# A change to a kernel

A Trainium2 kernel in raw Bass. Each change is traced through the code before it is run; then its result is given, and at the end why.

## The inputs

From the reference program:

~~~python
D_MODEL = 1024
BATCH = 1
SEQ = 256
DEPTH = 2
CHUNK = 64
Q_BLOCK = 128
HEAD_DIM = 64
A_HEADS = 8
A_KV_HEADS = 2
A_WINDOW = 128
A_WINDOW_CHUNKS = A_WINDOW // CHUNK
B_HEADS = 8
FORGET_BIAS_INIT = 2.0
C_HEADS = D_MODEL // (2 * HEAD_DIM)
A_Q = A_HEADS * HEAD_DIM
A_KV = A_KV_HEADS * HEAD_DIM
B_W = B_HEADS * HEAD_DIM
EVEN_IN = A_Q + 2 * A_KV + 3 * B_W + B_HEADS
EVEN_MIX = A_Q + B_W
C_QK = 2 * C_HEADS * HEAD_DIM
C_V = C_HEADS * 2 * HEAD_DIM
ODD_IN = 2 * C_QK + C_V
D_FF = 2816
N_EXPERTS = 8
TOP_K = 2
D_FF_EXPERT = 3584
MOE_BLOCK = 256
N_EVEN = (DEPTH + 1) // 2
N_ODD = DEPTH // 2
ALPHA = (2.0 * DEPTH) ** 0.25
BETA = (8.0 * DEPTH) ** -0.25
LN_EPS = 1e-5
RMS_EPS = 1e-5
NEG_INF = -1e30
kernel_name = "hybrid_swa_fox_diffattn_moe_deepnorm"
_drawn_inputs = setup_inputs
def setup_inputs(seed: int = 0) -> dict:
    key = jax.random.key(seed)
    ks = iter(jax.random.split(key, 32))
    def nrm(shape, scale):
        return scale * jax.random.normal(next(ks), shape, jnp.float32)
    D = D_MODEL
    return {
        "x": nrm((BATCH, SEQ, D), 1.0),
        "e_w_in": nrm((N_EVEN, D, EVEN_IN), D ** -0.5),
        "e_b_forget": FORGET_BIAS_INIT + nrm((N_EVEN, B_HEADS), 0.1),
        "e_sinks": nrm((N_EVEN, A_HEADS), 0.5),
        "e_w_out": nrm((N_EVEN, EVEN_MIX, D), BETA * EVEN_MIX ** -0.5),
        "e_ln1_g": 1.0 + nrm((N_EVEN, D), 0.02),
        "e_ln1_b": nrm((N_EVEN, D), 0.02),
        "e_w_gate": nrm((N_EVEN, D, D_FF), D ** -0.5),
        "e_w_up": nrm((N_EVEN, D, D_FF), D ** -0.5),
        "e_w_down": nrm((N_EVEN, D_FF, D), BETA * D_FF ** -0.5),
        "e_ln2_g": 1.0 + nrm((N_EVEN, D), 0.02),
        "e_ln2_b": nrm((N_EVEN, D), 0.02),
        "o_w_in": nrm((N_ODD, D, ODD_IN), D ** -0.5),
        "o_lambda_q1": nrm((N_ODD, HEAD_DIM), 0.1),
        "o_lambda_k1": nrm((N_ODD, HEAD_DIM), 0.1),
        "o_lambda_q2": nrm((N_ODD, HEAD_DIM), 0.1),
        "o_lambda_k2": nrm((N_ODD, HEAD_DIM), 0.1),
        "o_subln_g": 1.0 + nrm((N_ODD, 2 * HEAD_DIM), 0.02),
        "o_w_out": nrm((N_ODD, C_V, D), BETA * C_V ** -0.5),
        "o_ln1_g": 1.0 + nrm((N_ODD, D), 0.02),
        "o_ln1_b": nrm((N_ODD, D), 0.02),
        "o_w_router": nrm((N_ODD, D, N_EXPERTS), D ** -0.5),
        "o_w_gate": nrm((N_ODD, N_EXPERTS, D, D_FF_EXPERT), D ** -0.5),
        "o_w_up": nrm((N_ODD, N_EXPERTS, D, D_FF_EXPERT), D ** -0.5),
        "o_w_down": nrm((N_ODD, N_EXPERTS, D_FF_EXPERT, D), BETA * D_FF_EXPERT ** -0.5),
        "o_ln2_g": 1.0 + nrm((N_ODD, D), 0.02),
        "o_ln2_b": nrm((N_ODD, D), 0.02),
    }
def setup_inputs(seed=0):
    import zlib
    import numpy as np
    out = dict(_drawn_inputs(seed))
    spreads = {}
    factors = {'e_b_forget': 64.0,
     'e_sinks': 8.0,
     'o_lambda_q1': 3.264,
     'o_lambda_k1': 5.007,
     'o_lambda_q2': 3.233,
     'o_lambda_k2': 4.407,
     'o_subln_g': 7.521,
     'o_ln2_g': 7.793,
     'o_ln2_b': 7.844}
    for name, (base, spread) in spreads.items():
        noise = np.random.default_rng([zlib.crc32(name.encode()), seed]).standard_normal(out[name].shape)
        drawn = base * np.exp(spread * noise) if base else spread * noise
        out[name] = __import__('jax').numpy.asarray(drawn.astype(out[name].dtype))
    for name, factor in factors.items():
        out[name] = (out[name] * factor).astype(out[name].dtype)
    return out
~~~

## The kernel

This version passes the check below. Parts that the changes do not touch are left out, as marked.

~~~python
from contextlib import ExitStack
import numpy as np
import concourse.bass as bass
from concourse import mybir
ALU = mybir.AluOpType
ACT = mybir.ActivationFunctionType
AX_X = mybir.AxisListType.X
F32 = mybir.dt.float32
F32R = mybir.dt.float32r
I32 = mybir.dt.int32
P = 128
D = 1024
TOK = 256
TB = TOK // P
# ... lines 15 to 21 left out
D_FFE = 3584
# ... lines 23 to 28 left out
EC = D_FFE // 512
# ... lines 30 to 35 left out
PER_EXP = 6 * EC
SPLIT_AHEAD = 3
N_MOE = N_EXP * PER_EXP
# ... lines 39 to 41 left out
assert N_DENSE % DENSE_SLOTS == 0 and PER_EXP % SLOTS == 0
assert N_DENSE % SPLIT_AHEAD == 0 and PER_EXP % SPLIT_AHEAD == 0
FFN_ORDER = []
for _c in range(FC):
    FFN_ORDER += [("gate", _c), ("up", _c)] + ([("down", _c - 1)] if _c else [])
FFN_ORDER.append(("down", FC - 1))
# ... lines 48 to 56 stand in the diff
GROUPS = [("A", 0, 0), ("A", 1, 0), ("B", 0, 0), ("B", 1, 0),
          ("C", 0, 0), ("C", 1, 0), ("C", 0, 1), ("C", 1, 1)]
TR_BEFORE = [0]
for _kind, _qblk, _map in GROUPS:
    TR_BEFORE.append(TR_BEFORE[-1] + (2 * (_qblk + 1) if _kind != "C" or _map == 1 else 0))
# ... lines 62 to 64 left out
def hidden_after(what, c):
    if what == "up" and c in (0, FC - 1):
        return c
    if what == "down" and c + 1 < FC - 1:
# ... lines 69 to 74 left out
        return k % DENSE_SLOTS, k // DENSE_SLOTS + 1
    return moe_slot(k - N_DENSE)
def moe_slot(m):
    s = (m + DENSE_SLOTS) % SLOTS
# ... lines 79 to 85 stand in the diff
    with ExitStack() as ctx:
        def sb(name, shape, dt=F32):
            return ctx.enter_context(nc.sbuf_tensor(name, shape, dt))
        def sem(name):
            return ctx.enter_context(nc.semaphore(name))
# ... lines 91 to 94 left out
        acc = sb("acc", [P, TB, D])
        xt = sb("xt", [P, KT, 2, TOK], F32R)
        xth, xtl = xt[:, :, 0, :], xt[:, :, 1, :]
        hth = sb("hth", [P, 512], F32R)
        htl = sb("htl", [P, 512], F32R)
        htmp = sb("htmp", [P, 512])
# ... lines 101 to 103 left out
        ohot_t = sb("ohot_t", [P, TOK], F32R)
# ... lines 105 to 123 left out
        cum_rows = nc.dram_tensor("cum_rows", (8, TOK), F32, kind="Internal").ap()
# ... lines 125 to 129 left out
        x_rows = nc.dram_tensor("x_rows", (TOK, D), F32, kind="Internal").ap()
        extra = raw[:, DENSE_SLOTS * UNIT:]
        qa = extra[:, 0:1024].rearrange("p (b t) -> p b t", t=TOK)
        ka = extra[:, 1024:1536].rearrange("p (b t) -> p b t", t=TOK)
        qb = extra[:, 1536:2560].rearrange("p (b t) -> p b t", t=TOK)
        kb = extra[:, 2560:3584].rearrange("p (b t) -> p b t", t=TOK)
        ve = extra[:, 3584:4864].rearrange("p (t n) -> p t n", t=TB)
        fz = extra[:, 5376:5520].rearrange("p (i n) -> p i n", n=16)
        qo = extra[:, 0:2048].rearrange("p (b t) -> p b t", t=TOK)
        ko = extra[:, 2048:4096].rearrange("p (b t) -> p b t", t=TOK)
        vo = extra[:, 4096:6144].rearrange("p (t n) -> p t n", t=TB)
        S = [extra[:, 6144 + 2048 * i:8192 + 2048 * i].rearrange("p (h n) -> p h n", h=8) for i in range(2)]
        spare = biasb[:, :, :].rearrange("p h n -> p (h n)")
        xg = spare[:, 2048:3072]
# ... lines 144 to 146 left out
        def hidden(c):
            if c < FC - 1:
                return [t[:, :].rearrange("p (k n) -> p k n", k=2) for t in (hth, htl)]
            return xth[:, 0:2, :], xtl[:, 0:2, :]
        cum_t = biasb[0:8, 0, 0:TOK]
# ... lines 152 to 155 left out
        gate_sum = htmp[:, :].rearrange("p (k n) -> p k n", k=2)
        up_sum = work[:, 256:768].rearrange("p (k n) -> p k n", k=2)
        picked = [spare[:, D * i:D * i + D] for i in range(3)] + [y]
        xo = raw[:, (LAST_SLOT + 1) * UNIT:(LAST_SLOT + 2) * UNIT].rearrange("p (t n) -> p t n", t=TB)
        bias = work[:, 0:B_END]
        xt_plain = [spare[:, 2048 - D * tb:3072 - D * tb].rearrange("p (k n) -> p k n", k=KT) for tb in range(TB)]
        lam_in = extra[:, 5520:5712].rearrange("p (i n) -> p i n", n=DH)
        lam_in2 = biasb[:, 0, 0:DH]
        ohot = work[:, 1024:1280].rearrange("p (t s) -> p t s", t=TB)
# ... lines 165 to 177 stand in the diff
            return ps[5 + nn][:, :].rearrange("p (k n) -> p k n", k=4)
        rt = [spare[:, 16 * i:16 * i + 16].rearrange("p (t n) -> p t n", t=TB) for i in range(16)]
        r1 = [spare[:, 256 + 2 * i:258 + 2 * i] for i in range(9)]
        ident = con[:, C_ID:C_ID + 128]
# ... lines 182 to 185 left out
        ps = [ctx.enter_context(nc.psum_tensor(f"ps{i}", [P, 512], F32)) for i in range(8)]
# ... lines 187 to 257 left out
        g0_ps = sem("first_gather_parts_in_psum")
        g0_hi = sem("first_gather_parts_hi_ready")
        flag_rdy = sem("flag_ready")
        m_silu = sem("expert_silu")
        m_h = sem("expert_hidden")
# ... lines 263 to 268 stand in the diff
        pick_in = sem("picked_rows_in")
        zeros_rdy = sem("zeros_ready")
        slots_zero = sem("x_slots_zeroed")
        x_to_rdy = sem("x_slot_rows_known")
        x_put = sem("x_put_to_slots")
# ... lines 274 to 328 left out
        def _(sp):
# ... lines 330 to 334 left out
            sp.dma_start(x[:, 1, :], x_in[0, P:TOK, :]).then_inc(x_here[1], 16)
# ... lines 336 to 354 left out
            with sp.Fori(0, N_EXP - 1) as e:
                for j in range(PER_EXP):
# ... lines 357 to 359 left out
                    sp.wait_ge(lo_rdy, e * PER_EXP + (N_DENSE + j + 1))
                    load(w_moe[e * PER_EXP + (SLOTS + j)], moe_slot(SLOTS + j)[0])
            for m in range(SLOTS + (N_EXP - 1) * PER_EXP, N_MOE):
                if m == SLOTS + (N_EXP - 1) * PER_EXP + 4:
# ... lines 364 to 375 left out
            with sp.If(more > 0):
# ... lines 377 to 379 left out
                with sp.Fori(N_EXP, 2 * N_EXP - 1) as e:
                    for j in range(PER_EXP):
                        sp.wait_ge(lo_rdy, e * PER_EXP + (N_DENSE + j + 1))
                        load(w_moe[(e - N_EXP) * PER_EXP + (SLOTS + j)], moe_slot(SLOTS + j)[0])
                for m in range(SLOTS + (N_EXP - 1) * PER_EXP, N_PASS1):
# ... lines 385 to 391 left out
        def _(pool):
            pool.wait_ge(q0_hi, 1)
            pool.tensor_tensor(wlo[:, 0, 0:UNIT // 4], raw[:, 0:UNIT // 4], whi[:, 0, 0:UNIT // 4].bitcast(F32),
                               ALU.subtract).then_inc(q0_lo, 1)
# ... lines 396 to 416 left out
            def gather_rows(n):
                pool.wait_ge(ix_rdy, n - (N_EXP - 1))
                pool.wait_ge(ga_ps, n)
                pool.indirect_dma_start(out=xg, out_offset=None, in_=x_rows[:, :],
                                        in_offset=bass.IndirectOffsetOnAxis(ap=slot_tok[:, 0:1], axis=0),
                                        bounds_check=TOK - 1, oob_is_err=False).then_inc(ga_in, 16)
# ... lines 423 to 425 left out
            for tb in range(TB):
                pool.wait_ge(src_rdy, 7 + tb)
                pool.tensor_copy(acc[:, tb, :].rearrange("p (q k r) -> p q k r", q=4, k=KT),
# ... lines 429 to 431 left out
            for i in range(2 * TB):
                pool.indirect_dma_start(out=x_slots[:, :],
                                        out_offset=bass.IndirectOffsetOnAxis(ap=x_to[:, i:i + 1], axis=0),
                                        in_=acc[:, i // 2, :], in_offset=None,
                                        bounds_check=N_EXP * P - 1, oob_is_err=False).then_inc(x_put, 16)
            pool.wait_ge(x_put, 16 * 2 * TB)
            for n in range(1, N_EXP):
                pool.wait_ge(ga_ps, n)
                for q in range(4):
# ... lines 441 to 446 stand in the diff
            for i in range(2 * TB):
                pool.indirect_dma_start(out=picked[i], out_offset=None, in_=y_rows[:, :],
                                        in_offset=bass.IndirectOffsetOnAxis(ap=pick_row[:, i:i + 1], axis=0),
                                        bounds_check=N_EXP * P - 1, oob_is_err=False).then_inc(pick_in, 16)
# ... lines 451 to 463 left out
        def _(pe):
# ... lines 465 to 472 left out
            def turn(t, tiles=range(4), wait=True):
                src = acc if t in (1, 4) else x
# ... lines 475 to 498 left out
            def to_rows(k, bank, t=None, blocks=range(2)):
                h, l = as_cols(whi, k), as_cols(wlo, k)
                for b in blocks:
                    for kt in range(KT):
# ... lines 503 to 505 left out
                        r = three(ps[bank][:, b * TOK:(b + 1) * TOK], h[:, kt, c], l[:, kt, c],
                                  xth[:, kt, :], xtl[:, kt, :], kt == 0, kt == KT - 1)
                return r
            def to_rows_wide(k, bank, t=None):
                h, l = as_cols(whi, k), as_cols(wlo, k)
                for b in range(2):
                    for kt in range(KT):
# ... lines 513 to 516 left out
                        r = mm(ps[bank + b][:, 0:TOK], l[:, kt, c], xth[:, kt, :], start=False, stop=kt == KT - 1)
# ... lines 518 to 530 left out
            def to_cols(k, bank, n, blocks=range(TB)):
                h, l = as_cols(whi, k), as_cols(wlo, k)
                for tb in blocks:
                    for kt in range(KT):
# ... lines 535 to 539 left out
                        r = three(ps[bank][:, tb * 256:tb * 256 + n], xth[:, kt, t], xtl[:, kt, t],
                                  h[:, kt, 0:n], l[:, kt, 0:n], kt == 0, kt == KT - 1)
                return r
            def to_halves(k, second, seen, i):
                h, l = as_half(whi, k), as_half(wlo, k)
                for tb in range(TB):
# ... lines 546 to 548 left out
                    for n in range(4):
                        kt = 4 * second + n
                        r = three(ps[4 + tb][:, :], xth[:, kt, t], xtl[:, kt, t], h[:, n, :], l[:, n, :],
# ... lines 552 to 603 left out
            def cumulate():
# ... lines 605 to 608 left out
                o = ps[7][0:8, 0:TOK]
                mm(o[:, 0:P], logf[:, 0, :], tri, start=True, stop=True)
                mm(o[:, P:TOK], logf[:, 0, :], ones, start=True, stop=False)
                mm(o[:, P:TOK], logf[:, 1, :], tri, start=False, stop=True).then_inc(cum_ps, 1)
# ... lines 613 to 713 left out
            def down(c, tb, k):
# ... lines 715 to 727 left out
            for i, (what, c) in enumerate(FFN_ORDER):
# ... lines 729 to 742 left out
                else:
                    if c:
                        pe.wait_ge(f_gate if what == "gate" else f_up, c)
# ... lines 746 to 822 left out
            def scatter(n, tb):
# ... lines 824 to 826 left out
                for nn in range(2):
# ... lines 828 to 831 left out
                    mm(bank[:, :], ohot_t[:, tb * P:(tb + 1) * P], out_half(xth, nn), start=True, stop=False)
                    mm(bank[:, :], ohot_t[:, tb * P:(tb + 1) * P], out_half(xtl, nn),
                       start=False, stop=True).then_inc(sc_ps, 1)
            def scatter_last(n, nn):
# ... lines 836 to 843 left out
                for tb in range(TB):
                    mm(ps[TAIL_BANKS[2 * nn + tb]][:, :], ohot_t[:, tb * P:(tb + 1) * P], out_half(xth, nn),
# ... lines 846 to 848 left out
                for tb in range(TB):
                    mm(ps[TAIL_BANKS[2 * nn + tb]][:, :], ohot_t[:, tb * P:(tb + 1) * P], out_half(xtl, nn),
                       start=False, stop=True).then_inc(tail_ps, 1)
            def expert(e, last=False, again=False):
                def hidden_t(c):
                    pe.wait_ge(m_h, e * EC + (c + 1))
                    if c == 0 and again:
                        pe.wait_ge(sc_acc, e * 4 - (4 * N_EXP - 4))
                    for i in range(4):
                        r = pe.transpose(ps[4][:, i * P:(i + 1) * P], htmp[:, i * P:(i + 1) * P], ident)
                    r.then_inc(m_tr, 1)
                def down(c, half, j, r2, n):
                    hh, hl = expert_hidden(c, 2 * half + r2)
                    cc = slice(n * 512, n * 512 + 512)
                    return three(ps[5 + n][:, :], hh, hl, as_rows(whi, j)[:, r2, cc], as_rows(wlo, j)[:, r2, cc],
                                 c == 0 and half == 0 and r2 == 0, c == EC - 1 and half == 1 and r2 == 1)
                for j, (what, c, half) in enumerate(EXP_ORDER):
# ... lines 866 to 870 left out
                    pe.wait_ge(lo_rdy, e * PER_EXP + (N_DENSE + j + 1))
                    if what == "down":
                        if half == 0:
                            pe.wait_ge(m_lo, e * EC + (c + 1))
                        if c == 0 and half == 0:
                            pe.wait_ge(ye_rdy, e * 2 + 1)
                        if last and j == PER_EXP - 2:
                            for r2 in range(2):
                                r = down(c, 0, j, r2, 0)
                        elif last and j == PER_EXP - 1:
                            for r2 in range(2):
                                r = down(c, 1, j, r2, 0)
                            r.then_inc(y_half, 1)
                            for r2 in range(2):
                                r = down(c, 0, j - 1, r2, 1)
                            scatter_last(N_EXP, 0)
                            for r2 in range(2):
                                r = down(c, 1, j, r2, 1)
                        else:
                            for i in range(4):
                                r = down(c, half, j, i // 2, i % 2)
                    else:
                        bank = ps[(0 if what == "gate" else 2) + c % 2]
                        h, l = as_half(whi, j), as_half(wlo, j)
                        for i in range(4):
                            kt = 4 * half + i
                            r = three(bank[:, :], xth[:, kt, 0:P], xtl[:, kt, 0:P], h[:, i, :], l[:, i, :],
                                      kt == 0, kt == KT - 1)
                    r.then_inc(w_used, 1)
                    if j == 1 and again:
                        scatter(e, 0)
                    if j == 3 and again:
                        scatter(e, 1)
                    if j == 5 and (last or again):
                        if again:
                            pe.wait_ge(sc_acc, e * 4 - (4 * N_EXP - 3))
                        else:
                            pe.wait_ge(oh_rdy, 2)
                        for tb in range(TB):
                            r = pe.transpose(ps[7][:, tb * P:(tb + 1) * P], ohot[:, tb, :], ident)
                        r.then_inc(oht_ps, 1)
# ... lines 912 to 920 stand in the diff
            first_gather()
            with pe.Fori(0, N_EXP - 1) as e:
                expert(e)
            expert(N_EXP - 1, True)
# ... lines 925 to 927 left out
            with pe.If(more > 0):
# ... lines 929 to 931 left out
                with pe.Fori(N_EXP, 2 * N_EXP) as e:
                    expert(e, again=True)
# ... lines 934 to 938 left out
        def _(act):
            A = act.activation
            def hi(wait, used, j, slot):
# ... lines 942 to 944 left out
                A(unit(whi, j), raw[:, slot * UNIT:(slot + 1) * UNIT], ACT.Copy).then_inc(hi_rdy, 1)
# ... lines 946 to 951 left out
            def turned(t, tiles=range(4)):
                for i in tiles:
                    tb, half, bank = tile_of(t, i)
                    act.wait_ge(xt_ps, 4 * t + i + 1)
                    A(xt_plain[tb][:, 4 * half:4 * half + 4, :] if t == 5 else
                      xth[:, 4 * half:4 * half + 4, tb * P:(tb + 1) * P],
                      ps[bank][:, :].rearrange("p (k n) -> p k n", k=4), ACT.Copy,
# ... lines 959 to 966 left out
            def norm_root(n, tb):
                st = stats[:, tb, :]
                act.wait_ge(mean_rdy, 2 * n + tb + 1)
                link(A(spare[:, 1024:2048], acc[:, tb, :], ACT.Square, bias=st[:, 3:4], accum_out=st[:, 4:5]))
# ... lines 971 to 991 left out
            def probs_out(g):
# ... lines 993 to 997 left out
                for half in range(2):
                    for kt in range(GROUPS[g][1] + 1):
# ... lines 1000 to 1002 left out
                        A(PT[g][:, kt, half * 512:(half + 1) * 512], ps[prob_banks(g)[n % 2]][:, :],
                          ACT.Copy).then_inc(pt_ev, 1)
# ... lines 1005 to 1019 left out
            def evac_values(o, i, pair):
                for tb in range(TB):
# ... lines 1022 to 1025 left out
                    A(o[:, tb, :], ps[4 + tb][:, :], ACT.Copy).then_inc(in_ev, 1)
            def evac_even(i):
# ... lines 1028 to 1033 left out
                if i == 0:
                    A(ve[:, :, 0:A_KV], b[:, :, 0:A_KV], ACT.Copy)
                    r = A(fz[:, 0, :].rearrange("p (t n) -> p t n", t=TB), b[:, :, A_KV:A_KV + 8], ACT.Copy)
                elif i < 3:
                    for s in range(2):
                        blk = 2 * (i - 1) + s
                        r = A(qa[:, blk, :], b[:, s, :], ACT.Copy, scale=con[:, C_QS + blk:C_QS + blk + 1])
                elif i == 3:
                    A(ka[:, 0, :], b[:, 0, :], ACT.Copy)
                    A(ka[0:64, 1, :], b[64:128, 0, :], ACT.Copy)
                    r = A(ka[64:128, 1, :], b[0:64, 0, :], ACT.Copy)
                elif i < 6:
                    r = A(qb[:, 2 * (i - 4):2 * (i - 4) + 2, :], b, ACT.Copy, scale=DH ** -0.5)
                else:
                    r = A(kb[:, 2 * (i - 6):2 * (i - 6) + 2, :], b, ACT.Copy)
                r.then_inc(in_ev, 1)
            def evac_odd(i):
# ... lines 1051 to 1058 left out
                if i % 4 < 2:
                    for s in range(2):
                        r = A(qo[:, blk + s, :], b[:, s, :], ACT.Copy,
                              scale=con[:, C_QS + (blk + s) % 4:C_QS + (blk + s) % 4 + 1])
                else:
                    r = A(ko[:, blk:blk + 2, :], b, ACT.Copy)
# ... lines 1065 to 1067 left out
            A(lam[:, 0:1], con[:, 0:1], ACT.Copy)
            act.wait_ge(first_in, 16)
            A(whi[:, 0, 0:UNIT // 4], raw[:, 0:UNIT // 4], ACT.Copy).then_inc(q0_hi, 1)
            turned(0, (0,))
            A(whi[:, 0, UNIT // 4:UNIT // 2], raw[:, UNIT // 4:UNIT // 2], ACT.Copy).then_inc(q1_hi, 1)
            turned(0, (1,))
            act.wait_ge(loaded[0], 16)
            A(whi[:, 0, UNIT // 2:UNIT], raw[:, UNIT // 2:UNIT], ACT.Copy).then_inc(hi_rdy, 1)
            turned(0, (2, 3))
            act.wait_ge(second_in, 16)
            A(whi[:, 1, 0:UNIT // 2], raw[:, UNIT:UNIT + UNIT // 2], ACT.Copy).then_inc(second_hi, 1)
            act.wait_ge(loaded[1], 16)
            A(whi[:, 1, UNIT // 2:UNIT], raw[:, UNIT + UNIT // 2:2 * UNIT], ACT.Copy).then_inc(hi_rdy, 1)
            split(2)
            act.wait_ge(table_in, 16)
            for k in range(N_DENSE):
# ... lines 1084 to 1089 left out
                if K_FFN <= k < K_IN_O:
                    what, c = FFN_ORDER[k - K_FFN]
                    if what == "gate":
# ... lines 1093 to 1095 left out
                        for b in range(2):
                            A(gate_sum[:, b, :], ps[b][:, TOK:], ACT.Copy).then_inc(f_part, 1)
                        act.wait_ge(f_gate, c + 1)
                        A(htmp[:, :], htmp[:, :], ACT.Silu).then_inc(f_silu, 1)
                    if what == "up":
# ... lines 1101 to 1103 left out
                        for b in range(2):
                            A(up_sum[:, b, :], ps[2 + b][:, TOK:], ACT.Copy).then_inc(f_part, 1)
                    n = hidden_after(what, c)
                    if n is not None:
# ... lines 1108 to 1111 left out
                        A(hidden(n)[0], gate_sum, ACT.Copy).then_inc(f_hi, 1)
# ... lines 1113 to 1116 left out
                if k == 3:
                    act.wait_ge(cum_ps, 2)
                    A(cum_t, ps[7][0:8, 0:TOK], ACT.Copy).then_inc(cum_rdy, 1)
# ... lines 1120 to 1137 left out
                if k == K_OUT_O - 1:
                    for tb in range(TB):
                        if tb == 1:
                            act.wait_ge(o_ps, VALUE_ORDER.index(7) + 1)
                            for h, o in enumerate(heads_in_psum(1)):
                                r = A(spare[:, (8 + h) * P:(9 + h) * P], o, ACT.Square, accum_out=var[:, 1, h:h + 1])
# ... lines 1144 to 1147 left out
                        for h in range(4, 8):
                            r = A(acc[:, tb, h * P:(h + 1) * P], heads_in_psum(tb)[h], ACT.Copy,
# ... lines 1150 to 1153 left out
            act.wait_ge(top_v, 1)
            A(r1[3], r1[2], ACT.Exp).then_inc(top_s, 1)
            def gathered(n):
                for q in range(2):
# ... lines 1158 to 1175 stand in the diff
                            act.wait_ge(y_half, 1)
                            A(out_half(xth, 0), out_bank(0), ACT.Copy).then_inc(ye_rdy, 1)
                        act.wait_ge(w_used, e * PER_EXP + (N_DENSE + j + 1))
                        if not (last or again):
                            act.wait_ge(y_out, e * 16 + 16)
                        for nn in range(1 if last else 0, 2):
                            A(out_half(xth, nn) if last or again else y[:, nn * 512:(nn + 1) * 512].rearrange(
                                "p (k n) -> p k n", k=4), out_bank(nn), ACT.Copy).then_inc(ye_rdy, 1)
                    if j == 6 and last:
                        A(acc[:, :, :], x[:, :, :], ACT.Copy, scale=ALPHA).then_inc(acc_rdy, 1)
                    if j < PER_EXP - 3 or not last:
                        hi(e * (16 * (PER_EXP // SLOTS)) + 16 * n, e * PER_EXP + (N_DENSE + j + 1), j, s)
                    if j == 6 and (last or again):
# ... lines 1189 to 1197 stand in the diff
                        A(stats[:, 1, 5:6], eps[:, 0:1], ACT.Sqrt)
            for q in range(4):
                if q < 3:
                    act.wait_ge(g0_ps, q + 1)
                else:
                    act.wait_ge(ga_ps, 1)
                r = A(xth[:, 2 * q:2 * q + 2, 0:P], part_bank(q)[:, 0:2 * P].rearrange("p (k n) -> p k n", k=2), ACT.Copy)
# ... lines 1205 to 1207 left out
            A(stats[:, 1, 5:6], eps[:, 0:1], ACT.Silu)
# ... lines 1209 to 1214 left out
            with act.If(more > 0):
# ... lines 1216 to 1218 left out
                A(stats[:, 1, 5:6], eps[:, 0:1], ACT.Silu)
                gathered(N_EXP)
                with act.Fori(N_EXP, 2 * N_EXP) as e:
                    expert(e, again=True)
# ... lines 1223 to 1228 left out
        def _(dve):
# ... lines 1230 to 1234 left out
            def lo(count, j, slot):
                dve.wait_ge(hi_rdy, count)
                dve.tensor_tensor(unit(wlo, j), raw[:, slot * UNIT:(slot + 1) * UNIT],
                                  unit(whi, j).bitcast(F32), ALU.subtract).then_inc(lo_rdy, 1)
# ... lines 1239 to 1243 left out
            def turned(t, tiles=range(4)):
                for i in tiles:
# ... lines 1246 to 1249 left out
                    if t == 4:
                        dve.scalar_tensor_tensor(out=xtl[part], in0=plain, scalar=sub_g[:, 0:1],
                                                 in1=xth[part].bitcast(F32), op0=ALU.mult,
                                                 op1=ALU.subtract).then_inc(xtl_rdy, 1)
                    else:
                        dve.tensor_tensor(xtl[part], plain, xth[part].bitcast(F32), ALU.subtract).then_inc(xtl_rdy, 1)
            def score_max(g):
# ... lines 1257 to 1263 left out
                for i, h in enumerate(SCORE_ORDER):
                    dve.wait_ge(s_ps, 4 * g + i // 2 + 1)
                    bank, c0 = score_at(h)
                    dve.tensor_tensor_reduce(
# ... lines 1268 to 1271 left out
                        op0=ALU.subtract if kind == "B" else ALU.add, op1=ALU.max,
# ... lines 1273 to 1280 left out
            def head_out(g):
# ... lines 1282 to 1289 left out
                o = acc[:, qblk, (0 if kind == "A" else 512):(512 if kind == "A" else 1024)]
# ... lines 1291 to 1308 left out
            def head_norm(qblk):
                if qblk == 0:
                    for half, bank in enumerate(OUT_BANKS[6]):
                        if half == 0:
                            dve.wait_ge(o_left, 1)
                        else:
                            dve.wait_ge(o_ps, VALUE_ORDER.index(6) + 1)
                        link(dve.tensor_copy(spare[:, half * 512:(half + 1) * 512], ps[bank][:, :]))
                        for h in range(4 * half, 4 * half + 4):
                            r = dve.tensor_tensor_reduce(out=spare[:, (16 + h) * P:(17 + h) * P], in0=heads_in_psum(0)[h],
                                                         in1=spare[:, h * P:(h + 1) * P], scale=1.0, scalar=0.0,
# ... lines 1320 to 1324 left out
            def head_norm_end(qblk):
# ... lines 1326 to 1329 left out
                dve.tensor_tensor(acc[:, qblk, 0:512].rearrange("p (h n) -> p h n", h=4),
# ... lines 1331 to 1389 left out
            dve.memset(htmp[:, 0:P], 0.0).then_inc(zeroed, 1)
# ... lines 1391 to 1408 left out
            for k in range(N_DENSE):
# ... lines 1410 to 1415 left out
                if K_FFN <= k < K_IN_O:
                    what, c = FFN_ORDER[k - K_FFN]
                    if what != "down":
                        n0, o, done = (0, gate_sum, f_gate) if what == "gate" else (2, up_sum, f_up)
                        for b in range(2):
                            dve.wait_ge(f_part, 4 * c + n0 + b + 1)
                            r = dve.tensor_tensor(o[:, b, :], ps[n0 + b][:, 0:TOK], o[:, b, :], ALU.add)
                        r.then_inc(done, 1)
                    if what == "up":
# ... lines 1425 to 1428 left out
                    if n is not None:
                        h, l = hidden(n)
                        dve.wait_ge(f_hi, n + 1)
                        dve.tensor_tensor(l, gate_sum, h.bitcast(F32), ALU.subtract).then_inc(f_lo, 1)
# ... lines 1433 to 1436 left out
                if k == 5:
                    dve.wait_ge(cum_in, 16)
                    for h in range(8):
                        for b in range(TB):
                            c = slice(P * b, P * b + P * (b + 1))
                            r = dve.scalar_tensor_tensor(
                                out=biasb[:, h, c], in0=cum_all[:, h, 0:P * (b + 1)],
                                scalar=cumtok[:, b, h:h + 1], in1=bias[:, B_B + P * b:B_B + P * b + P * (b + 1)],
                                op0=ALU.subtract, op1=ALU.subtract)
                    r.then_inc(bb_rdy, 1)
                    dve.wait_ge(bb_rdy, 1)
                if k == 0:
                    dve.wait_ge(small_in, 5 * 16)
                    link(dve.tensor_scalar(snk[:, 1, :], snk[:, 0, :], -1.0, None, ALU.mult))
                    link(dve.tensor_tensor_reduce(out=htmp[:, 0:DH], in0=lam_in[:, 0, :], in1=lam_in[:, 1, :], scale=1.0,
                                                  scalar=0.0, op0=ALU.mult, op1=ALU.add, accum_out=lam[:, 0:1]))
                    dve.tensor_tensor_reduce(out=htmp[:, DH:2 * DH], in0=lam_in[:, 2, :], in1=lam_in2, scale=1.0,
# ... lines 1454 to 1460 left out
                if k == 1:
                    dve.wait_ge(lam_s, 1)
                    link(dve.tensor_tensor(lam[:, 2:3], lam[:, 1:2], lam[:, 0:1], ALU.subtract))
# ... lines 1464 to 1469 left out
                    link(dve.tensor_tensor(fz[:, 5, :], fz[:, 2, :], fz[:, 5, :], ALU.subtract))
# ... lines 1471 to 1474 left out
                if k == 1:
# ... lines 1476 to 1479 left out
                    dve.tensor_tensor(logf[:, :, :], fz[:, 8, :].rearrange("p (t n) -> p t n", t=TB),
                                      fz[:, 7, :].rearrange("p (t n) -> p t n", t=TB), ALU.subtract).then_inc(fg_v, 1)
# ... lines 1482 to 1495 left out
            def second_unit_lo(part):
# ... lines 1497 to 1499 left out
                return dve.tensor_tensor(unit(wlo, j)[:, c], raw[:, s * UNIT:(s + 1) * UNIT][:, c],
                                         unit(whi, j)[:, c].bitcast(F32), ALU.subtract)
# ... lines 1502 to 1521 left out
            dve.tensor_tensor(r1[2], lg2[:, :, 1], lg2[:, :, 0], ALU.subtract).then_inc(top_v, 1)
# ... lines 1523 to 1528 left out
            def slot_rows():
# ... lines 1530 to 1532 left out
                link(dve.tensor_tensor(oh2, chosen, oh1, ALU.subtract))
# ... lines 1534 to 1538 left out
            def expert_out_lo(n, last):
                for nn in range(2):
                    dve.wait_ge(ye_rdy, 2 * n + (nn + 2))
                    r = dve.tensor_tensor(out_half(xtl, nn), out_bank(nn), out_half(xth, nn).bitcast(F32), ALU.subtract)
                    if nn == 1:
                        r.then_inc(yl_rdy, 1)
                    elif last:
# ... lines 1546 to 1551 left out
            def gathered(n):
                dve.wait_ge(ga_hi, n + 1)
                for q in range(2):
                    part = (slice(None), slice(4 * q, 4 * q + 4), slice(0, P))
                    r = dve.tensor_tensor(xtl[part], ps[1 + 2 * q][:, :].rearrange("p (k n) -> p k n", k=4),
                                          xth[part].bitcast(F32), ALU.subtract)
                    r.then_inc(ga_left if q == 0 else ga_lo, 1)
            def rows_turned(n, half):
                if half == 0:
                    dve.wait_ge(ga_in, n * 64)
                else:
                    dve.wait_ge(m_h, n * EC - 1)
# ... lines 1564 to 1567 left out
            def scattered(n, tb):
                for nn in range(2):
                    i = 2 * tb + nn
                    o = acc[:, tb, nn * 512:(nn + 1) * 512]
# ... lines 1572 to 1574 left out
                                             op0=ALU.mult, op1=ALU.add).then_inc(sc_acc, 1)
            def scattered_last(n, nn):
                for tb in range(TB):
                    o = acc[:, tb, nn * 512:(nn + 1) * 512]
                    dve.wait_ge(tail_ps, 4 * (n // N_EXP - 1) + 2 * nn + tb + 1)
# ... lines 1580 to 1590 stand in the diff
            def picked_sum(i):
                if i == 0:
                    dve.wait_ge(pick_in, 16 * 2 * TB)
                o = acc[:, i // 2, :]
                link(dve.scalar_tensor_tensor(out=o, in0=picked[i], scalar=pick_gate[:, i:i + 1], in1=o,
                                              op0=ALU.mult, op1=ALU.add))
            def expert(e, last=False, again=False):
                for j, (what, c, half) in enumerate(EXP_ORDER):
                    if last and j in ROWS_AT:
                        gates_and_rows(ROWS_AT.index(j))
                    if last and j in PICK_AT:
                        picked_sum(PICK_AT.index(j))
                    if j == 1 and again:
                        scattered(e, 0)
# ... lines 1605 to 1619 stand in the diff
                        one_hot(e, e)
                    if j == 6 and again:
                        dve.wait_ge(oht_ps, e - (N_EXP - 2))
                        one_hot(e + 1, e + 1)
# ... lines 1624 to 1630 stand in the diff
            for q in range(4):
                if q < 3:
                    dve.wait_ge(g0_hi, q + 1)
                else:
                    dve.wait_ge(ga_hi, 1)
                part = (slice(None), slice(2 * q, 2 * q + 2), slice(0, P))
                r = dve.tensor_tensor(xtl[part], part_bank(q)[:, 0:2 * P].rearrange("p (k n) -> p k n", k=2),
                                      xth[part].bitcast(F32), ALU.subtract)
# ... lines 1639 to 1679 left out
            def last_norm(n):
# ... lines 1681 to 1684 left out
                for tb in range(TB):
                    dve.wait_ge(mean_rdy, 2 * n + tb + 1)
                    r = dve.scalar_tensor_tensor(out=xo[:, tb, :], in0=acc[:, tb, :], scalar=stats[:, tb, 3:4],
# ... lines 1688 to 1702 left out
            with dve.If(more > 0):
# ... lines 1704 to 1711 left out
                with dve.Fori(N_EXP, 2 * N_EXP) as e:
                    expert(e, again=True)
# ... lines 1714 to 1718 left out
def constants():
# ... lines 1720 to 1729 left out
    c[:, C_TOK:C_TOK + TB] = np.arange(TOK).reshape(TB, P).T
    t, s = np.arange(TOK)[:, None], np.arange(TOK)[None, :]
# ... lines 1732 to 1734 left out
    for at, valid in ok.items():
        full = np.where(valid, 0.0 if at == B_B else near, -1e30 if at == B_B else -1e34)
        b[:, at:at + P] = full[0:P, 0:P]
        b[:, at + P:at + BIAS_W] = full[P:TOK, :]
# ... lines 1739 to 1748 left out
def dense_stream(e_w_in, e_w_out, e_w_gate, e_w_up, e_w_down, o_w_in, o_w_out):
# ... lines 1750 to 1756 left out
    gate, up, down = col_units(e_w_gate), col_units(e_w_up), row_units(e_w_down)
    part = {"gate": gate, "up": up, "down": down}
# ... lines 1759 to 1762 left out
def expert_stream(w_gate, w_up, w_down):
    out = np.empty((N_MOE + SPLIT_AHEAD, P, UNIT), w_gate.dtype)
    for e in range(N_EXP):
        for j, (what, c, half) in enumerate(EXP_ORDER):
            if what == "down":
                r = c * 512 + half * 256
                u = w_down[e, r:r + 256].reshape(2, P, D)
            else:
                w = w_gate if what == "gate" else w_up
                u = w[e, half * 512:half * 512 + 512, c * 512:(c + 1) * 512].reshape(4, P, 512)
            out[e * PER_EXP + j] = u.transpose(1, 0, 2).reshape(P, UNIT)
# ... lines 1774 to 1803 left out
~~~

## The check

Each version is built for the chip and then run in the instruction-level simulator with its race detector on. The run must end, and the outputs must be finite and agree with the reference within bounds. A version can fail by a data race, a semaphore race, a deadlock, NaN or inf, wrong values, a read of memory that it has not written, or a refusal by the build. The simulator fills memory that was never written with NaN and refuses most reads of bytes that still belong to an earlier tile.

## Change 1, to the kernel above

~~~diff
--- before.py
+++ after.py
@@ -48,9 +48,15 @@
 EXP_ORDER = []
 for _c in range(EC):
     EXP_ORDER += [("gate", _c, 0), ("gate", _c, 1), ("up", _c, 0), ("up", _c, 1)]
-    if _c:
-        EXP_ORDER += [("down", _c - 1, 0), ("down", _c - 1, 1)]
-EXP_ORDER += [("down", EC - 1, 0), ("down", EC - 1, 1)]
+    if _c > 1:
+        EXP_ORDER += [("down", _c - 2, 0), ("down", _c - 2, 1)]
+for _c in (EC - 2, EC - 1):
+    EXP_ORDER += [("down", _c, 0), ("down", _c, 1)]
+MOVED = EC - 1
+UP_END = [EXP_ORDER.index(("up", _c, 1)) for _c in range(EC)]
+MOVE_AT = {UP_END[_c] + 1: _c for _c in range(MOVED)}
+SQUARES_AT = {UP_END[_c] + 5: _c for _c in range(MOVED)}
+HIDDEN_AT = {UP_END[_c] + 6: _c for _c in range(MOVED)}
 C_ID, C_TRI, C_QS, C_IOTA, C_REV, C_TOK, C_ROW, C_END = 0, 128, 384, 388, 516, 524, 526, 534
 BIAS_W = 384
 B_A, B_B, B_C, B_END = 0, 384, 768, 1152
@@ -79,7 +85,7 @@
     return s, (N_DENSE // DENSE_SLOTS if s < DENSE_SLOTS else 0) + m // SLOTS + 1
 LAST_SLOT = moe_slot(N_MOE - SLOTS)[0]
 TAIL_BANKS = (7, 4, 0, 2)
-ROWS_TURN = (PER_EXP - 10, PER_EXP - 9)
+ROWS_TURN = (PER_EXP - 11, PER_EXP - 10)
 PICK_AT = (26, 29, 32, 35)
 ROWS_AT = (0, 2, 4, 6, 8, 10, 12)
 def trunk(nc, x_in, w_dense, w_moe, cst, bias_cst, vec_rows, sinks, b_forget, lam_rows, subln, w_router, out):
@@ -165,13 +171,18 @@
         def out_half(t, nn):
             return t[:, 4 - 4 * nn:8 - 4 * nn, P:TOK]
         def expert_hidden(c, f):
-            if c < EC - 1:
+            if c < EC - 1 and c % 2 == 0:
                 return hth[:, f * P:(f + 1) * P], htl[:, f * P:(f + 1) * P]
-            return xth[:, f, P:TOK], xtl[:, f, P:TOK]
+            f0 = 4 if c < EC - 1 else 0
+            return xth[:, f0 + f, P:TOK], xtl[:, f0 + f, P:TOK]
         def expert_hidden_all(c):
-            if c < EC - 1:
+            if c < EC - 1 and c % 2 == 0:
                 return [t[:, :].rearrange("p (k n) -> p k n", k=4) for t in (hth, htl)]
-            return [t[:, 0:4, P:TOK] for t in (xth, xtl)]
+            f0 = 4 if c < EC - 1 else 0
+            return [t[:, f0:f0 + 4, P:TOK] for t in (xth, xtl)]
+        h_rows = [htmp[:, :], spare[:, 512:1024]]
+        h_moved = [spare[:, 1024:1536], spare[:, 1536:2048]]
+        h_turned = [acc[:, 0, 0:512], acc[:, 0, 512:1024]]
         def part_bank(q):
             return ps[(2, 3, 6, 5)[q]]
         def out_bank(nn):
@@ -263,6 +274,7 @@
         m_tr = sem("expert_hidden_t_in_psum")
         m_hi = sem("expert_hidden_hi")
         m_lo = sem("expert_hidden_lo")
+        h_in = [sem(f"expert_hidden_moved_{i}") for i in range(2)]
         xr_out = sem("x_rows_written")
         y_out = sem("expert_out_rows_written")
         pick_rdy = sem("picked_rows_known")
@@ -441,6 +453,11 @@
                     pool.dma_start(xg[32 * q:32 * q + 32, :].rearrange("s (u c) -> s u c", u=4),
                                    x_slots[n * P:(n + 1) * P, 256 * q:256 * q + 256].rearrange(
                                        "(u s) c -> s u c", u=4)).then_inc(ga_in, 16)
+                for c in range(MOVED):
+                    h, l = expert_hidden_all(c)
+                    pool.wait_ge(m_hi, (n - 1) * EC + c + 1)
+                    pool.tensor_tensor(l, h_turned[c % 2].rearrange("p (k n) -> p k n", k=4), h.bitcast(F32),
+                                       ALU.subtract).then_inc(m_lo, 1)
             pool.wait_ge(pick_rdy, 1)
             pool.wait_ge(y_out, 16 * N_EXP)
             pool.wait_ge(ga_ps, N_EXP)
@@ -912,9 +929,9 @@
                     if j == 8 and again:
                         pe.wait_ge(oht_rdy, e - (N_EXP - 2))
                         find_rows(e + 1)
-                    if (what, half) == ("gate", 1) and c:
+                    if (what, half) == ("gate", 1) and c and (last or again):
                         hidden_t(c - 1)
-                    if j == PER_EXP - 4:
+                    if j == PER_EXP - 5:
                         hidden_t(EC - 1)
                     if j == PER_EXP - 3 and again:
                         turn_rows(e + 1)
@@ -1158,18 +1175,29 @@
                     act.wait_ge(ga_ps, n + 1)
                     r = A(xth[:, 4 * q:4 * q + 4, 0:P], ps[1 + 2 * q][:, :].rearrange("p (k n) -> p k n", k=4), ACT.Copy)
                 r.then_inc(ga_hi, 1)
-            def gated(e, j, c):
+            def gated(e, j, c, moved):
                 act.wait_ge(w_used, e * PER_EXP + (N_DENSE + j + 1))
-                A(htmp[:, :], ps[c % 2][:, :], ACT.Silu).then_inc(m_silu, 1)
-            def hidden_hi(e, c):
+                if moved:
+                    A(h_rows[c % 2].rearrange("p (q f r) -> p f q r", q=4, f=4),
+                      ps[c % 2][:, :].rearrange("p (f q r) -> p f q r", q=4, f=4), ACT.Silu).then_inc(m_silu, 1)
+                else:
+                    A(htmp[:, :], ps[c % 2][:, :], ACT.Silu).then_inc(m_silu, 1)
+            def hidden_hi(e, c, moved=False):
                 act.wait_ge(m_tr, e * EC + (c + 1))
-                A(expert_hidden_all(c)[0], ps[4][:, :].rearrange("p (k n) -> p k n", k=4), ACT.Copy).then_inc(m_hi, 1)
+                A(expert_hidden_all(c)[0], (h_turned[c % 2] if moved else ps[4][:, :]).rearrange("p (k n) -> p k n", k=4),
+                  ACT.Copy).then_inc(m_hi, 1)
+            def hidden_move(e, c):
+                act.wait_ge(m_h, e * EC + (c + 1))
+                for q in range(4):
+                    for u in range(4):
+                        act.dma_start(h_moved[c % 2][32 * q:32 * q + 32, P * u:P * u + P],
+                                      h_rows[c % 2][32 * u:32 * u + 32, P * q:P * q + P]).then_inc(h_in[c % 2], 16)
             def expert(e, last=False, again=False):
                 for j, (what, c, half) in enumerate(EXP_ORDER):
                     s, n = moe_slot(j + SPLIT_AHEAD)
                     if (what, half, c) == ("up", 1, EC - 1):
-                        gated(e, j, c)
-                    if j == PER_EXP - 4:
+                        gated(e, j, c, False)
+                    if j == PER_EXP - 5:
                         hidden_hi(e, EC - 1)
                     if j == PER_EXP - 1:
                         if last:
@@ -1189,9 +1217,13 @@
                         act.wait_ge(oht_ps, e - (N_EXP - 2))
                         A(ohot_t[:, :], ps[7][:, 0:256], ACT.Copy).then_inc(oht_rdy, 1)
                     if (what, half) == ("up", 1) and c < EC - 1:
-                        gated(e, j, c)
-                    if (what, half) == ("gate", 1) and c:
+                        gated(e, j, c, not (last or again))
+                    if (what, half) == ("gate", 1) and c and (last or again):
                         hidden_hi(e, c - 1)
+                    if j in MOVE_AT and not (last or again):
+                        hidden_move(e, MOVE_AT[j])
+                    if j in HIDDEN_AT and not (last or again):
+                        hidden_hi(e, HIDDEN_AT[j], True)
                     if j == PER_EXP - 3 and not last:
                         gathered(e + 1)
                     if j == PER_EXP - 3 and last:
@@ -1580,11 +1612,26 @@
                     dve.scalar_tensor_tensor(out=o, in0=ps[TAIL_BANKS[2 * nn + tb]][:, :],
                                              scalar=gates[:, tb, n:n + 1], in1=o, op0=ALU.mult, op1=ALU.add,
                                              accum_out=stats[:, tb, nn:nn + 1]).then_inc(tail_acc, 1)
-            def gated(e, c):
+            def gated(e, c, moved):
                 dve.wait_ge(m_silu, e * EC + (c + 1))
-                dve.tensor_tensor(htmp[:, :], htmp[:, :], ps[2 + c % 2][:, :], ALU.mult).then_inc(m_h, 1)
-            def hidden_lo(e, c):
+                if moved:
+                    h = h_rows[c % 2].rearrange("p (q f r) -> p f q r", q=4, f=4)
+                    dve.tensor_tensor(h, h, ps[2 + c % 2][:, :].rearrange("p (f q r) -> p f q r", q=4, f=4),
+                                      ALU.mult).then_inc(m_h, 1)
+                else:
+                    dve.tensor_tensor(htmp[:, :], htmp[:, :], ps[2 + c % 2][:, :], ALU.mult).then_inc(m_h, 1)
+            def hidden_squares(e, c):
+                dve.wait_ge(h_in[c % 2], e * (256 * MOVED // 2) + 256 * (c // 2 + 1))
+                if c == 0:
+                    dve.wait_ge(x_put, 16 * 2 * TB)
+                if c > 1:
+                    dve.wait_ge(m_lo, e * EC + (c - 1))
+                dve.transpose(h_turned[c % 2].rearrange("p (f u s) -> p f u s", f=4, u=4),
+                              h_moved[c % 2].rearrange("p (u f r) -> p f u r", f=4, u=4)).then_inc(m_tr, 1)
+            def hidden_lo(e, c, after_moved=False):
                 dve.wait_ge(m_hi, e * EC + (c + 1))
+                if after_moved:
+                    dve.wait_ge(m_lo, e * EC + MOVED)
                 h, l = expert_hidden_all(c)
                 dve.tensor_tensor(l, ps[4][:, :].rearrange("p (k n) -> p k n", k=4), h.bitcast(F32),
                                   ALU.subtract).then_inc(m_lo, 1)
@@ -1605,15 +1652,17 @@
                     if j == 3 and again:
                         scattered(e, 1)
                     if (what, half, c) == ("up", 1, EC - 1):
-                        gated(e, c)
-                    if j == PER_EXP - 4:
-                        hidden_lo(e, EC - 1)
+                        gated(e, c, False)
+                    if j == PER_EXP - 5:
+                        hidden_lo(e, EC - 1, not (last or again))
                     if j == PER_EXP - 1 and (last or again):
                         expert_out_lo(e, last)
                     if j < PER_EXP - 3 or not last:
                         lo(e * PER_EXP + (N_DENSE + j + SPLIT_AHEAD + 1), j, moe_slot(j + SPLIT_AHEAD)[0])
                     if (what, half) == ("up", 1) and c < EC - 1:
-                        gated(e, c)
+                        gated(e, c, not (last or again))
+                    if j in SQUARES_AT and not (last or again):
+                        hidden_squares(e, SQUARES_AT[j])
                     if j in ROWS_TURN and not (last or again):
                         rows_turned(e + 1, ROWS_TURN.index(j))
                     if j == 3 and last:
@@ -1624,7 +1673,7 @@
                     if j == 9 and again:
                         dve.wait_ge(ix_ps, e - (N_EXP - 2))
                         dve.tensor_copy(slot_tok[:, :], ps[7][:, 256:257]).then_inc(ix_rdy, 1)
-                    if (what, half) == ("gate", 1) and c:
+                    if (what, half) == ("gate", 1) and c and (last or again):
                         hidden_lo(e, c - 1)
                     if j == PER_EXP - 3 and not last:
                         gathered(e + 1)
~~~

### Trace

1. Hunks in order.
 - `EXP_ORDER`: down c now follows up c+2. New tables `UP_END`, `MOVE_AT`, `SQUARES_AT`, `HIDDEN_AT`, with `MOVED = 6`.
 - `ROWS_TURN` goes from (32, 33) to (31, 32).
 - `expert_hidden`/`expert_hidden_all`: odd c below 6 lives in `xth/xtl[:, 4:8, P:TOK]`. New views: `h_rows` (htmp, spare 512:1024), `h_moved` (spare 1024:2048), `h_turned` (acc block 0).
 - Two new semaphores, `h_in`.
 - Pool: low part of moved hiddens, incrementing `m_lo`.
 - PE: `hidden_t(c-1)` only for last/again; `hidden_t(6)` at j=37 instead of 38.
 - ACT: `gated` permutes columns, `hidden_move` issues 16 DMAs, `hidden_hi` reads `h_turned`.
 - DVE: permuted `gated`, `hidden_squares`, and `hidden_lo` with an `m_lo` wait.

2. Schedule with EC=7, PER_EXP=42. Units: c=0 at 0-3, c=1 at 4-7, c=2 at 8-11, then down0 at 12,13; c=3 14-17, down1 18,19; c=4 20-23, down2 24,25; c=5 26-29, down3 30,31; c=6 32-35, down4 36,37; down5 38,39; down6 40,41. The total is 42, and the asserts hold. `UP_END` = 3,7,11,17,23,29,35. Moves at 4,8,12,18,24,30; squares at 8,12,16,22,28,34; hidden at 9,13,17,23,29,35. The host's `expert_stream` uses the same list, so the weights follow.

3. Do the values arrive in the right place? PSUM column f·128+q·32+r of token row 32u+s is written to `h_rows[32u+s, q·128+f·32+r]`. The DMA puts partition 32u+s, block q, at `h_moved[32q+s, 128u+f·32+r]`. The view `p (u f r) -> p f u r` offers 32-wide blocks (f,u). The VectorE transpose swaps inside 32×32 blocks, as the Trainium skill states, giving `h_turned[32q+r, f·128+32u+s]`. That is hidden f·128+(32q+r) for token 32u+s, exactly what the PE transposes put into `ps[4]`. The up factor in `gated` uses the same permutation. Correct.

4. `h_in` counts: 16 DMAs of 16 give 256 per move, three moves per parity per expert. The wait is `e * 768 + 256 * (c // 2 + 1)`, so e=0,c=0: 256; c=4: 768; e=6,c=5: 5376. Can a later move on one parity fill an earlier wait? Move 2 waits `m_h` 3, from DVE gated(2) at j=11, which follows squares(0) at j=8 on DVE. Move 3 (j=18) needs gated(3) at 17, after squares(1) at 12. Move 0 of the next expert follows squares(4) at 28. Each wait sees its full sum before more increments start.

5. Reuse of `h_rows` and `h_moved`. ACT writes `h_rows[0]` for c=2 at j=11. It passed `hidden_hi(0)` at j=9, waiting for `m_tr`, which DVE gives after `h_in` and its read of `h_moved[0]`. So both source and destination are free. c=3: 13 before 17. c=6 writes htmp at 35, after hidden(4) at 29. At the next expert's c=0, ACT's wait on `m_tr` for c=6 proves that PE has read htmp.

6. `h_turned`. Squares(c) for c>1 waits `m_lo >= e*EC + c - 1`: Pool's subtraction c-2 is done, and Pool waited `m_hi`, so ACT's read is done too. For c=0,1 of the next expert, `hidden_lo(6)` has waited `m_lo >= e*7+6`. Does acc still feed the scatter into `x_slots` in expert 0? `if c == 0: dve.wait_ge(x_put, 64)` covers all four DMAs before the first overwrite. In the last expert, ACT rewrites acc at j=6 after `w_used` waits; PE's down5 waited `m_lo` from Pool's last read.

7. Hidden buffers. hth for c=2 is overwritten at j=17; ACT's `hi` at j=16 waited for unit 16 used, past down0 at 13. c=3 at 23 follows down1 at 19; c=4 at 29 follows 25; c=5 at 35 follows 31. Pool writes the low half only after `m_hi`. For last/again, hidden(2) comes at 15, after ACT's j=14 wait; down0 ended at 13. In the last expert `out_half(xth, 0)` is the same 4:8 range as c=5; it is written after `y_half`, which follows down5 on PE. The unfinished down6 reads 0:4, so no overlap.

8. `ps[4]` in last/again: the old order had down(c-1)'s `m_lo` wait before the next transpose; down now lags. hidden_t(1) at j=9 waits `m_h` 2, from DVE gated(1) at j=7, and `hidden_lo(0)` ran on DVE at j=5 after `m_hi`. Both reads precede. For c=6: hidden_lo(5) at 33, gated(6) at 35, hidden_t(6) after 37. Ordered.

9. Mixed increments. `m_tr`: DVE six, then PE one; PE needs `m_h` 7, which DVE raises at 35 after squares(5) at 34. `m_lo`: Pool six, then DVE, which waits for e·7+6. Pool's next expert starts behind later `m_hi`. The last expert has all seven on DVE. No wait can be met by the wrong increment.

10. Could the engines block each other? ACT j=35 does gated(6), hi(35), then hidden_hi(5). DVE j=34 squares needs DMAs issued at ACT j=30. PE down5 at 38 needs Pool's part c=5, from hidden_hi(5). PE up to 37 needs lo from DVE j=34 only. hidden_lo(6) at DVE 37 needs Pool's sixth, already fed. Pool at n waits `ga_ps >= n`, already due for expert n-1, issues the gather, then subtracts, so `ga_in` n·64 at j=31 is met. No cycle.

11. `ROWS_TURN`: `gathered` reads `ps[1]` and `ps[3]`, the c=5 gate and up banks. DVE gated(5) at 29 waits `m_silu` and itself reads `ps[3]`; turns at 31 and 32 follow. Gate/up 6 use banks 0 and 2.

12. Spare ranges: xg is 2048:3072, `rt/r1` end at 274; no overlap with 512:2048. `picked` writes there wait `y_out` for the earlier experts, after their hiddens were consumed. The zero source and Pool's copy source are on lines left out. Legality: Pool's operands are all SBUF, as the skill requires, and patterns have at most three free dimensions. The body of `rows_turned` is left out, so the transpose's acceptance of a stepped view is not shown there.

13. No fault follows from the printed lines. The riskiest new access is the DVE transpose into acc while scatter DMAs may still read it; `dve.wait_ge(x_put, 16 * 2 * TB)` closes it. The remaining doubt is hidden users of spare 512:2048. The forecast is a pass.

Verdict before the run: it passes the check (chance of passing: 79 in 100).

### Result

The version passed the check. It also gave the right result on a Trainium2 chip.

## Why change 1 passed

A near version failed with a semaphore race:

~~~text
SemaphoreRace: DVE (I-8655) waits for semaphore $193 expert_hidden_moved >= 256, which can be met by Activation (I-6973) (incremented it to 16), Activation (I-6974) (incremented it to 32), Activation (I-6975) (incremented it to 48), Activation (I-6976) (incremented it to 64), Activation (I-6977) (incremented it to 80), Activation (I-6978) (incremented it to 96), Activation (I-6979) (incremented it to 112), Activation (I-6980) (incremented it to 128), Activation (I-6981) (incremented it to 144), Activation (I-6982) (incremented it to 160), Activation (I-6983) (incremented it to 176), Activation (I-6984) (incremented it to 192), Activation (I-6985) (incremented it to 208), Activation (I-6986)  [cut]
~~~

From that version to this one:

~~~diff
--- before.py
+++ after.py
@@ -275,5 +275,5 @@
         m_hi = sem("expert_hidden_hi")
         m_lo = sem("expert_hidden_lo")
-        h_in = sem("expert_hidden_moved")
+        h_in = [sem(f"expert_hidden_moved_{i}") for i in range(2)]
         xr_out = sem("x_rows_written")
         y_out = sem("expert_out_rows_written")
@@ -1192,5 +1192,5 @@
                     for u in range(4):
                         act.dma_start(h_moved[c % 2][32 * q:32 * q + 32, P * u:P * u + P],
-                                      h_rows[c % 2][32 * u:32 * u + 32, P * q:P * q + P]).then_inc(h_in, 16)
+                                      h_rows[c % 2][32 * u:32 * u + 32, P * q:P * q + P]).then_inc(h_in[c % 2], 16)
             def expert(e, last=False, again=False):
                 for j, (what, c, half) in enumerate(EXP_ORDER):
@@ -1622,5 +1622,5 @@
                     dve.tensor_tensor(htmp[:, :], htmp[:, :], ps[2 + c % 2][:, :], ALU.mult).then_inc(m_h, 1)
             def hidden_squares(e, c):
-                dve.wait_ge(h_in, e * (256 * MOVED) + 256 * (c + 1))
+                dve.wait_ge(h_in[c % 2], e * (256 * MOVED // 2) + 256 * (c // 2 + 1))
                 if c == 0:
                     dve.wait_ge(x_put, 16 * 2 * TB)
~~~

The easiest break is counting DMA completions. `hidden_move` issues 16 DMAs, each adding 16, so one chunk adds 256. ACT may issue chunk 1's move at j=8, because `act.wait_ge(m_h, e * EC + (c + 1))` then needs only DVE's `gated` of chunk 1 at j=7. DVE reaches `hidden_squares(0)` after that, at j=8, so chunks 0 and 1 can be in flight together.

With one `h_in`, the near version's wait for 256 could be filled partly by chunk 1 while chunk 0 still lands. The message says this: the wait `>= 256` "can be met by" many Activation increments. Its list is cut, so chunk 1's part in it is likely rather than printed. The DMA page states the same hazard: two DMAs in flight on one semaphore can fill each other's count.

The line that holds is `.then_inc(h_in[c % 2], 16)`, with the wait `e * (256 * MOVED // 2) + 256 * (c // 2 + 1)`. The next move on that parity, chunk 2 at j=12, needs `gated` of chunk 2, which DVE runs at j=11 after `hidden_squares(0)`. Three moves per parity give 768 per expert, matching 256·6//2.

The trace in hindsight. The forecast was right. Step 4 decided it: it showed that no later move on the same parity can start before the earlier wait has passed, and its 256, 768 and 5376 recount correctly.

Step 10 is false in "PE up to 37 needs lo from DVE j=34 only": at j=36 `down` of chunk 4 also waits for `m_lo` at e·7+5. Pool supplies that after `hidden_hi` at ACT j=29 and the transpose at DVE j=28, so there is still no cycle.

Step 12 left open the zero source, Pool's copy source and `rows_turned`, which rest on left-out lines, and step 13 left the other users of spare 512:2048. The pass settles these for the simulator, and the correct chip result supports it.

To carry over. When a change puts DMAs for alternating buffers in flight, check whether the next buffer's DMAs can be issued ordered neither after the wait on the previous ones nor after the increments that this wait counts. If so, give each buffer its own semaphore and recount its waits per loop trip.
